# A change to a kernel

A Trainium2 kernel in raw Bass. Each change is traced through the code before it is run; then its result is given, and at the end why.

## The inputs

From the reference program:

~~~python
D_MODEL = 1024
BATCH = 1
SEQ = 256
DEPTH = 2
CHUNK = 64
N_MIXERS = 3
ALPHA = (2.0 * DEPTH) ** 0.25
BETA = (8.0 * DEPTH) ** -0.25
LN_EPS = 1e-5
RMS_EPS = 1e-6
SC_WIDTH = 3
MLA_HEADS = 8
QK_NOPE = 128
QK_ROPE = 64
V_HEAD = 128
Q_LORA = 3 * D_MODEL // 8
KV_LORA = D_MODEL // 4
ROPE_THETA = 10000.0
Q_BLOCK = 128
CONF_WIDTH = 31
D_FF = 4 * D_MODEL
N_A = len(range(0, DEPTH, N_MIXERS))
N_B = len(range(1, DEPTH, N_MIXERS))
N_C = len(range(2, DEPTH, N_MIXERS))
N_A_LAYERS = DEPTH // 2
N_B_LAYERS = DEPTH - N_A_LAYERS
EPS = 1e-6
D_RNN = D_MODEL
RG_HEADS = 4
RG_BLOCK = D_RNN // RG_HEADS
CONV_W = 4
RG_C = 8.0
HEAD_DIM = 128
N_HEADS = D_MODEL // HEAD_DIM
D_ATT = N_HEADS * HEAD_DIM
MOBA_BLOCK = 256
MOBA_TOPK = 3
Q_CHUNK = 16
NEG_INF = -1e30
_drawn_inputs = setup_inputs
def setup_inputs(seed=0):
    out = dict(first_inputs(seed))
    for name, value in second_inputs(seed + 1).items():
        if name != "x":
            out[name + "_2"] = value
    return out
def setup_inputs(seed=0):
    import zlib
    import numpy as np
    out = dict(_drawn_inputs(seed))
    spreads = {}
    factors = {'mla_g_q': 8.0,
     'mla_g_kv': 8.0,
     'mla_w_uk': 2.856,
     'norm_g_2': 8.0,
     'rg_conv_b_2': 7.553,
     'rg_b_a_2': 8.0,
     'rg_b_x_2': 8.0,
     'kv_norm_g_2': 8.0,
     'kv_mod_b_2': 8.0,
     'final_norm_g_2': 2.82}
    for name, (base, spread) in spreads.items():
        noise = np.random.default_rng([zlib.crc32(name.encode()), seed]).standard_normal(out[name].shape)
        drawn = base * np.exp(spread * noise) if base else spread * noise
        out[name] = jnp.asarray(drawn.astype(out[name].dtype))
    for name, factor in factors.items():
        out[name] = (out[name] * factor).astype(out[name].dtype)
    return out
~~~

## The kernel

This version passes the check below. Parts that the changes do not touch are left out, as marked.

~~~python
from contextlib import ExitStack
import concourse.bass as bass
import numpy as np
from concourse import mybir
F32 = mybir.dt.float32
F32R = mybir.dt.float32r
ALU = mybir.AluOpType
ACT = mybir.ActivationFunctionType
AXX = mybir.AxisListType.X
P = 128
SEQ, D, D_FF = 256, 1024, 4096
TB = SEQ // P
KT = D // P
HEADS = 8
NOPE, ROPE = 128, 64
Q_LORA, KV_LORA = 384, 256
QT, CT = Q_LORA // P, KV_LORA // P
# ... lines 18 to 29 left out
AHEAD = 4
# ... lines 31 to 38 left out
    def add(phase, kind, n, cols=PIECE):
# ... lines 40 to 86 left out
    return phase in ("ff0", "ff1") and (kind == "up" and g >= 2 or kind == "down" and g == FFG - 1)
# ... lines 88 to 95 left out
STREAM = stream_table()
AT = {item: n for n, item in enumerate(STREAM)}
# ... lines 98 to 133 left out
NORMS = ("init", "ln0", "ln1", "ln2", "rs1", "rs2kv")
TR = {key: n for n, key in enumerate((name, b, q) for name in NORMS for b in range(TB) for q in range(2))}
SCALED = ("rs1", "rs2kv")
PARTS = {name: 4 if name in SCALED else 2 for name in NORMS}
# ... lines 138 to 140 left out
    for phase, groups in GROUPS.items():
        t.extend((phase, g, b) for g in range(groups - TAIL[phase]) for b in range(TB if phase != "mo" else 1))
# ... lines 143 to 150 left out
def last_unit(phase, kind, n):
    if kind == "up":
# ... lines 153 to 158 left out
SQUARES = {"rs1": 2 * TB, "rs2": 2 * TB, "rs3": TB + len(LAST)}
ROOTS = {"ln0": TB, "ln1": TB, "latent": 2 * TB, "ln2": TB, "ln3": 2 * TB, "rs2": TB, "rs3": TB}
HIDDEN = {"sc": MXG, "ff0": FFG, "ff1": FFG, "rg": MXG}
SIGNALS = {
    "relu": {"ff0": FFG, "ff1": FFG},
    "hidden_high": HIDDEN,
    "hidden_low": {p: n - FILL * (p in ("ff0", "ff1")) for p, n in HIDDEN.items()},
    "token_hidden": {"ff0": FILL, "ff1": FILL},
    "turned": {"ff0": FILL, "ff1": FILL},
# ... lines 168 to 171 left out
    "z_ready": {"rs1": 2 * TB, "rs2": 2 * TB},
    "xT_high": {p: TB * PARTS[p] for p in NORMS},
    "xT_low": {p: TB * PARTS[p] for p in NORMS},
    "staged_0": {p: 2 * TB for p in SCALED},
# ... lines 176 to 184 left out
def nth(signal, phase, i=0):
    count = 0
    if signal == "rstd_ready":
        phase, i = {"ln3": ("ln3", 2 * i), "rs1": ("ln3", 2 * i + 1)}.get(phase, (phase, i))
    for p, n in SIGNALS[signal].items():
        if p == phase:
            return count + i + 1
        count += n
    raise KeyError((signal, phase))
COL_WIDTHS = {"mod_b": 2 * NMOD, "norm_g0": KT, "norm_g1": KT, "kv_g": KT,
# ... lines 195 to 201 left out
MOD = {name: KT * n for n, name in enumerate(["shift0", "scale0", "gate0", "shift1", "scale1", "gate1",
                                              "kv_shift", "kv_scale"])}
def build(nc, weights, gates_in, x_in, cols_in, consts_in, rows_in, out):
    with ExitStack() as ctx:
        def sb(name, shape, dt=F32):
            return ctx.enter_context(nc.sbuf_tensor(name, shape, dt))
# ... lines 208 to 214 left out
        stage = sb("stage", [P, 2, 512])
        rows = sb("rows", [P, 2, D])
        consts = sb("consts", [P, 2 * P + 2 * SEQ])
        ones = sb("ones", [P, P])
# ... lines 219 to 230 left out
        kT_f, area_f = flat(kT), flat(area)
        c_row, c_half = kT_f[:, 1024:], area_f[:, 1024:]
# ... lines 233 to 243 left out
        def col(name, n=0):
            return cols[:, COL[name] + n:COL[name] + n + 1]
        def colrange(name, n=KT, start=0):
            return cols[:, COL[name] + start:COL[name] + start + n]
        def mcol(name, n):
            return modcol[:, MOD[name] + n:MOD[name] + n + 1]
        def mrange(name):
            return modcol[:, MOD[name]:MOD[name] + KT]
        Y = [[ctx.enter_context(nc.psum_tensor(f"Y{b}{h}", [P, 512], F32)) for h in range(2)] for b in range(TB)]
        bank = [ctx.enter_context(nc.psum_tensor(f"bank{n}", [P, 512], F32)) for n in range(PBANKS)]
        modulation = {"rs1": (lambda kt: A0[:, kt:kt + 1], lambda kt: mcol("shift0", kt)),
                      "rs2kv": (lambda kt: AK[:, kt:kt + 1], lambda kt: mcol("kv_shift", kt)),
                      "rs2": (lambda kt: A1[:, kt:kt + 1], lambda kt: mcol("shift1", kt))}
        def tok(b):
            return slice(b * P, (b + 1) * P)
        def sem(name):
            return ctx.enter_context(nc.semaphore(name))
        raw_in = [sem(f"raw_in{n}") for n in range(RAW)]
        half_high, half_low = sem("half_high"), sem("half_low")
        w_high_ready = sem("w_high_ready")
        raw_done = sem("raw_done")
        product = sem("product")
        transposed = sem("transposed")
        summed = sem("summed")
        evacuated = [sem(f"evacuated{n}") for n in range(PBANKS)]
        latent = sem("latent")
        c_in, c_tanh, mod_ready = sem("c_in"), sem("c_tanh"), sem("mod_ready")
        S = {name: sem(name) for name in SIGNALS}
        relu, hidden_high, hidden_low = S["relu"], S["hidden_high"], S["hidden_low"]
        x_in_done = [sem(f"x_in_done{b}") for b in range(TB)]
        part_in = [sem(f"part_in{n}") for n in range(3)]
        ident_in_done, consts_in_done, cols_in_done = sem("ident_in_done"), sem("consts_in_done"), sem("cols_in_done")
        gain_in, shift_in, key_turn_in = sem("gain_in"), sem("shift_in"), sem("key_turn_in")
        ones_ready, lam_exp_in, lam_exp = sem("ones_ready"), sem("lam_exp_in"), sem("lam_exp")
        prm_ready, columns_ready = sem("prm_ready"), sem("columns_ready")
        kpe_ready, lora_ready, lora_high, lora_low, rope_ready = sem("kpe_ready"), sem("lora_ready"), sem("lora_high"), sem("lora_low"), sem("rope_ready")
        crossed_ready, scored = sem("crossed_ready"), sem("scored")
        u_ready, conv_ready = sem("u_ready"), sem("conv_ready")
        gates_in_done = [sem(f"gates_in_done{n}") for n in range(2)]
        gate_tanh, decay_ready, ratio_ready, root_ready = sem("gate_tanh"), sem("decay_ready"), sem("ratio_ready"), sem("root_ready")
        square_ready, rg_hidden = sem("square_ready"), sem("rg_hidden")
        gated_ready, scan_ready = sem("gated_ready"), sem("scan_ready")
        dve_chain, pool_chain = sem("dve_chain"), sem("pool_chain")
        touched, gained = sem("touched"), sem("gained")
        last_scaled = [sem(f"last_scaled{h}") for h in range(2)]
        last_half, final_gain, out_ready, out_done = sem("last_half"), sem("final_gain"), sem("out_ready"), sem("out_done")
        def bank_of(*key):
            return bank[UN[key] % PBANKS]
        def last_bank(c0, c1, unit):
            return unit("last")[:, 0:c1 - c0] if c1 == D else Y[1][c0 // 512][:, 0:c1 - c0]
        def await_product(eng, *key):
            eng.wait_ge(product, UN[key] + 1)
        def u_bank(g):
            return Y[g // 2][g % 2]
# ... lines 298 to 301 left out
        def await_transposed(eng, *key):
            eng.wait_ge(transposed, TR[key] + 1)
# ... lines 304 to 319 left out
        area_v = area_f.rearrange("p (b n) -> p b n", b=TB)
# ... lines 321 to 325 left out
        def score_tile(phase, h, b):
            if phase == "mla":
                return bank_of(phase, "S", h)[:, 0:P] if b == 0 else Y[1][h % 2][:, 0:SEQ]
# ... lines 329 to 331 left out
        def nth_score(phase, h, b):
            pair = (h - h % GT, h - h % GT + 1)
            return nth("row_max", phase, TB * pair[0] + score_order(phase, pair).index((h, b)))
# ... lines 335 to 340 left out
        def _(sp):
# ... lines 342 to 353 left out
            for s, (kind, n) in enumerate(STREAM):
                if s >= RAW:
                    sp.wait_ge(raw_done, s - RAW + 1)
# ... lines 357 to 366 left out
                which = {("sc", "down", 0): 0, ("ff0", "up", 8): 1, ("ff1", "up", 0): 2, ("ff1", "up", 8): 3}.get(key)
# ... lines 368 to 370 left out
                if key == ("rg", "u", 3):
                    await_transposed(sp, "rs1", TB - 1, 1)
# ... lines 373 to 398 left out
        def _(pe):
# ... lines 400 to 409 left out
            def await_piece(n):
                pe.wait_ge(raw_done, AT["w", n] + 1)
            def await_xT(phase, b, kt):
                tiles_of_part = KT // PARTS[phase]
                if kt % tiles_of_part == 0:
                    pe.wait_ge(S["xT_low"], nth("xT_low", phase, PARTS[phase] * b + kt // tiles_of_part))
            def await_high(phase, b, kt):
                tiles_of_part = KT // PARTS[phase]
                if kt % tiles_of_part == 0:
                    pe.wait_ge(S["xT_high"], nth("xT_high", phase, PARTS[phase] * b + kt // tiles_of_part))
# ... lines 420 to 442 left out
            def up(n, key, tile0=0, kts=KT, xh=xT_h, xl=xT_l):
# ... lines 444 to 496 left out
            def turn_pair(phase, b):
                pe.wait_ge(S["token_hidden"], nth("token_hidden", phase, b))
# ... lines 499 to 502 left out
            def turn(phase, g):
                pe.wait_ge(S["token_hidden"], nth("token_hidden", phase, g))
# ... lines 505 to 526 left out
            def down(phase, g, b, th=hT_h, tl=hT_l, inside=lambda: None):
# ... lines 528 to 531 left out
                if th is hT_h:
# ... lines 533 to 535 left out
                    else:
                        pe.wait_ge(hidden_low, nth("hidden_low", phase, g - FILL * (phase in ("ff0", "ff1"))))
# ... lines 538 to 563 left out
            def transposes(name, src, signal=None, blocks=range(TB), z_name=None):
                for b in blocks:
                    for q in range(2):
                        if signal:
                            pe.wait_ge(S[signal], nth(signal, name, 2 * b + q))
                        if z_name:
                            pe.wait_ge(S["z_ready"], nth("z_ready", z_name, 2 * b + (1 if (z_name, b) == ("rs1", 1) else q)))
# ... lines 571 to 574 left out
            def feed_forward(phase, fresh, early=None):
# ... lines 576 to 583 left out
                up_block(first[2], PI[phase, "up", 2], 1, fresh).then_inc(product, 1)
# ... lines 585 to 592 left out
            def gate_row(layer, n):
                dst = open_unit("gate", layer, n)
                pe.wait_ge(columns_ready, 2 * layer + n + 1)
                repeated = area_f if layer == 0 else rows[:, 1, :]
                in_order("gate", layer, n)
                for i in range(4):
                    t = 4 * n + i
                    last = nc.tensor.transpose(dst[:, i * P:(i + 1) * P], repeated[:, t * P:(t + 1) * P], ident)
                last.then_inc(product, 1)
# ... lines 602 to 660 left out
            def keep_busy(dst, rhs, times):
                for _ in range(times):
                    mm(dst[:, 0:rhs.shape[-1]], ones[:, :], rhs, start=True, stop=True)
            idle_bank = bank[PBANKS - 1]
            pe.wait_ge(ones_ready, 1)
            keep_busy(idle_bank, ones[:, :], 10)
# ... lines 667 to 670 left out
            keep_busy(idle_bank, ones[:, :], 5)
            for g in range(MXG):
                for kind in "ChB":
                    up(PI["sc", kind, g], ("sc", kind, g))
# ... lines 675 to 679 left out
            def latent_kv(b):
# ... lines 681 to 684 left out
                token_major(Y[b][1][:, 0:KV_LORA], i, KT, KV_LORA, 0, KV_LORA, b, xT_h, xT_l, True, True).then_inc(latent, 1)
            def latent_q(b, n):
                i, width = PI["mla", "dq", n], Q_LORA + ROPE
                await_piece(i)
                last = token_major(Y[b][0][:, 0:width], i, KT // 2, width, 0, width, b, xT_h[:, 4 * n:4 * n + 4, :],
# ... lines 690 to 719 left out
            for n in range(4):
                up(PI["mla", "uk", 0], ("mla", "k", n), 2 * n, CT, *ckv)
# ... lines 722 to 750 left out
            feed_forward("ff1", "ln2")
            pe.wait_ge(ones_ready, 1)
            def turn_input(g):
                await_evacuated(pe, "rg", "u", g)
                for t in range(GT):
                    for b in range(TB):
                        last = nc.tensor.transpose(u_bank(g)[:, t * SEQ + b * P:t * SEQ + (b + 1) * P],
                                                   buf_a[:, g, b * SEQ + t * P:b * SEQ + (t + 1) * P], ident)
                last.then_inc(u_ready, 1)
            inputs = [open_unit("rg", "u", g) for g in range(2)]
            transposes("rs1", z, blocks=[0], z_name="rs1")
            quarter = [range(0, KT // 2), range(KT // 2, KT)]
            for kt in range(0, KT, 2):
                for g in range(2):
                    high_tokens(inputs[g], PI["rg", "u", g], 0, "rs1", range(kt, kt + 2))
                for g in range(2):
                    low_tokens(inputs[g], PI["rg", "u", g], 0, "rs1", range(kt, kt + 2))
            transposes("rs1", z, blocks=[1], z_name="rs1")
            for n in range(2):
                gate_row(0, n)
            in_order("rg", "u", 0)
            up_block(inputs[0], PI["rg", "u", 0], 1, "rs1").then_inc(product, 1)
            in_order("rg", "u", 1)
            up_block(inputs[1], PI["rg", "u", 1], 1, "rs1", quarter[0])
            turn_input(0)
            up_block(inputs[1], PI["rg", "u", 1], 1, "rs1", quarter[1]).then_inc(product, 1)
            def input_tile(g, t, part=range(KT)):
                n = PI["rg", "u", g]
                await_piece(n)
                dst = u_bank(g)[:, t * SEQ:(t + 1) * SEQ]
# ... lines 781 to 801 left out
            for g in range(1, MXG + 1):
# ... lines 803 to 807 left out
                if g - 1 in GATE_FIRST:
                    up(PI["rg", "g", g - 1], ("rg", "g", g - 1))
                for kind in "ax":
                    gate_product(kind, g - 1)
                if g - 1 not in GATE_FIRST:
                    up(PI["rg", "g", g - 1], ("rg", "g", g - 1))
# ... lines 814 to 817 left out
            def moba_values(b, n, between=lambda: None):
                dst = open_unit("mo", "v", b, n)
                for i in range(2):
# ... lines 821 to 824 left out
                    for pair in (range(4 * i, 4 * i + 2), range(4 * i + 2, 4 * i + 4)):
                        for kt in pair:
# ... lines 827 to 830 left out
                        for kt in pair:
# ... lines 832 to 839 left out
            for n in range(2):
                gate_row(1, n)
# ... lines 842 to 845 left out
            for g in range(MXG):
                up(PI["mo", "k", g], ("mo", "k", g))
# ... lines 848 to 889 left out
        def _(pool):
# ... lines 891 to 895 left out
            nc.gpsimd.memset(ones[:, :], 1.0).then_inc(ones_ready, 1)
# ... lines 897 to 902 left out
                                                     RMS_EPS * D, ALU.add, ALU.add))
                        nc.gpsimd.tensor_tensor(rstd[:, b:b + 1], ve[:, b:b + 1], minus_half[:, 0:1], ALU.pow)\
                            .then_inc(S["rstd_ready"], 1)
                    else:
                        pool.wait_ge(S["var_ready"], nth("var_ready", name, b))
                        root(slice(b, b + 1), mv[:, b, 1:2], LN_EPS)
            def root(n, src, epsilon):
                link(nc.gpsimd.tensor_scalar(ve[:, n], src, 1.0, epsilon, ALU.mult, ALU.add))
                nc.gpsimd.tensor_tensor(rstd[:, n], ve[:, n], minus_half[:, 0:n.stop - n.start], ALU.pow)\
                    .then_inc(S["rstd_ready"], 1)
            def repeated_columns(layer, n):
                dst = area_f if layer == 0 else rows[:, 1, :]
                for i in range(4):
                    t = 4 * n + i
                    last = nc.gpsimd.tensor_scalar(dst[:, t * P:(t + 1) * P], ones[:, :], mcol(f"gate{layer}", t), None, ALU.mult)
                last.then_inc(columns_ready, 1)
            pool.wait_ge(ident_in_done, 16)
            roots("ln0")
            roots("ln1")
            for b in range(TB):
# ... lines 923 to 925 left out
                    root(slice(n, n + 1), msq[:, n:n + 1], RMS_EPS)
            roots("ln2")
            def first_low(name, part):
                pool.wait_ge(S["xT_high"], nth("xT_high", name, part))
                pool.wait_ge(S["xT_low"], nth("xT_low", name, part) - 1)
                q, c = part // 2, part % 2 * 2 * P
                nc.gpsimd.tensor_tensor(xT_l[:, 2 * part:2 * part + 2, tok(0)],
                                        stage[:, q, c:c + 2 * P].rearrange("p (t s) -> p t s", t=2),
                                        xT_h[:, 2 * part:2 * part + 2, tok(0)].bitcast(F32), ALU.subtract)\
                    .then_inc(S["xT_low"], 1)
            roots("ln3", "rs1", blocks=[0])
            pool.wait_ge(mod_ready, 1)
            repeated_columns(0, 0)
            first_low("rs1", 0)
            roots("ln3", blocks=[1])
            for part in (1, 2, 3):
                first_low("rs1", part)
            roots("rs1", blocks=[1])
            repeated_columns(0, 1)
            pool.wait_ge(rg_hidden, MXG)
            for n in range(2):
                repeated_columns(1, n)
            roots("rs2", blocks=[0])
            for part in (1, 2, 3):
                first_low("rs2kv", part)
            roots("rs2", blocks=[1])
            roots("rs3", blocks=[0])
            pool.wait_ge(S["squares"], nth("squares", "rs3", 3))
            link(nc.gpsimd.tensor_scalar(last_sums[:, 0:1], ssum[:, 2:3], ssum[:, 3:4], RMS_EPS * D, ALU.add, ALU.add))
# ... lines 955 to 958 left out
        def _(act):
# ... lines 960 to 965 left out
            def split_ahead(key, ahead=AHEAD):
                while done[0] < len(PIECES) and done[0] <= PI[key] + ahead:
                    n = done[0]
                    s = AT["w", n]
                    if n == 1:
                        part_high(2, 1, 0, PIECE // 2)
                    act.wait_ge(raw_in[s % RAW], 16 * (s // RAW + 1))
                    if n >= RING:
                        await_piece_used(act, n - RING)
                    start = PIECE // 2 if n <= 1 else 0
                    nc.scalar.copy(w_high[:, n % RING, start:COLS[n]], raw[:, s % RAW, start:COLS[n]]).then_inc(w_high_ready, 1)
                    done[0] += 1
# ... lines 978 to 991 left out
            def norm_transposed(name, blocks=range(TB)):
                for b in blocks:
                    for q in range(2):
                        await_transposed(act, name, b, q)
                        src = Y[b][q][:, :].rearrange("p (t s) -> p t s", t=4)
                        nc.scalar.copy(xT_h[:, 4 * q:4 * q + 4, tok(b)], src).then_inc(S["xT_high"], 1)
            def rms_squares(name, source, b):
                for h in range(2):
                    cut = slice(h * 512, (h + 1) * 512)
                    act.wait_ge(S["x_ready"], nth("x_ready", source, 2 * b + h))
                    squared = rows[:, 0, cut] if (name, b) == ("rs3", 0) else z[:, b, cut]
                    nc.scalar.activation(squared, x[:, b, cut], ACT.Square, accum_out=ssum[:, 2 * b + h:2 * b + h + 1])\
# ... lines 1004 to 1009 left out
            def stage_two(b, q, pair, gain, shift):
                for i in (2 * pair, 2 * pair + 1):
                    last = nc.scalar.activation(stage[:, q, i * P:(i + 1) * P], Y[b][q][:, i * P:(i + 1) * P],
                                                ACT.Identity, scale=gain(4 * q + i), bias=shift(4 * q + i))
                last.then_inc(S[f"staged_{q}"], 1)
            def staged_high(name, b, q, pair):
                act.wait_ge(S[f"staged_{q}"], nth(f"staged_{q}", name, 2 * b + pair))
                t0 = 4 * q + 2 * pair
                nc.scalar.copy(xT_h[:, t0:t0 + 2, tok(b)], stage[:, q, 2 * pair * P:(2 * pair + 2) * P].rearrange("p (t s) -> p t s", t=2))\
                    .then_inc(S["xT_high"], 1)
            def scaled_transposed(name, b, gain, shift):
                await_transposed(act, name, b, 0)
                earlier = nth("xT_low", name, PARTS[name] * b) - 1
                if earlier > 0:
                    act.wait_ge(S["xT_low"], earlier)
                for pair in range(2):
                    stage_two(b, 0, pair, gain, shift)
                    staged_high(name, b, 0, pair)
                for pair in range(2):
                    staged_high(name, b, 1, pair)
            def scaled_alone(name, b, gain, shift):
                for q in range(2):
                    await_transposed(act, name, b, q)
                    for pair in range(2):
                        stage_two(b, q, pair, gain, shift)
                        staged_high(name, b, q, pair)
            def queries_high(b):
                gain, shift = modulation["rs2"]
                act.wait_ge(S["xT_low"], nth("xT_low", "rs2kv", PARTS["rs2kv"] * TB - 1))
                for i in range(4):
                    last = nc.scalar.activation(stage[:, b, i * P:(i + 1) * P], Y[b][0][:, i * P:(i + 1) * P],
                                                ACT.Identity, scale=gain(i), bias=shift(i))
                last.then_inc(S["staged_0"], 1)
                act.wait_ge(S["staged_0"], len(SCALED) * 2 * TB + b + 1)
                nc.scalar.copy(hT_h[:, 0:4, tok(b)], stage[:, b, :].rearrange("p (t s) -> p t s", t=4)).then_inc(S["queries_high"], 1)
# ... lines 1045 to 1049 left out
            def feed_forward(phase):
                turned_high(phase, 0)
                split_ahead((phase, "up", 0))
                for g in range(1, FFG):
                    if g >= FILL:
                        split_ahead((phase, "up", g))
                    await_product(act, phase, g)
                    if g >= 2:
                        if g - 2 < FILL:
                            act.wait_ge(S["token_hidden"], nth("token_hidden", phase, g - 2))
# ... lines 1060 to 1064 left out
                    if g == FILL - 1:
                        split_ahead((phase, "up", g))
# ... lines 1067 to 1069 left out
            def exponentials(phase, heads):
# ... lines 1071 to 1073 left out
                for h, b in order:
                    act.wait_ge(S["row_max"], nth_score(phase, h, b if phase == "mla" else TB - 1))
                    keys, c = (b + 1) * P, TB * (h % 2) + b
                    last = nc.scalar.activation(buf_a[:, h % 2, b * SEQ:b * SEQ + keys], score_tile(phase, h, b),
                                                ACT.Exp, bias=nmx[:, c:c + 1], accum_out=rsum[:, c:c + 1])
                    if (h, b) == [pair for pair in order if pair[0] == h][-1]:
# ... lines 1080 to 1087 left out
            def outputs_high(phase, heads):
                for h in heads:
# ... lines 1090 to 1094 left out
                    src = bank_of(phase, "O", h)[:, 0:SEQ] if phase == "mla" else stage[:, h % 2, 0:SEQ]
                    nc.scalar.copy(th[:, t, :], src).then_inc(S["o_high"], 1)
            def tanh_of_c(n):
                act.wait_ge(c_in, 16 * n)
                nc.scalar.activation(c_half, c_row, ACT.Tanh, scale=0.5).then_inc(c_tanh, 1)
            norm_transposed("init", [0])
            await_transposed(act, "init", 1, 0)
            nc.scalar.copy(xT_h[:, 0:4, tok(1)], Y[1][0][:, :].rearrange("p (t s) -> p t s", t=4)).then_inc(S["xT_high"], 1)
            part_high(0, 0, 0, 512)
            await_transposed(act, "init", 1, 1)
            nc.scalar.copy(xT_h[:, 4:8, tok(1)], Y[1][1][:, :].rearrange("p (t s) -> p t s", t=4)).then_inc(S["xT_high"], 1)
# ... lines 1106 to 1121 left out
            nc.scalar.activation(prm[:, 7, :], prm[:, 6, :], ACT.Exp, scale=-1.0).then_inc(lam_exp, 1)
# ... lines 1123 to 1131 left out
            def latent_high(kind, b):
                await_evacuated(act, "mla", kind, b)
                t0, kts, src = (QT, CT, buf_b[:, 1, b * CT * P:(b + 1) * CT * P]) if kind == "tkv" else (0, QT, stage[:, b, 0:QT * P])
# ... lines 1135 to 1185 left out
            first_relu("ff1")
            norm_transposed("ln2", [1])
            feed_forward("ff1")
            split_ahead(("ff1", "down", FFG - 1), 4)
            rms_squares("rs1", "ln3", 0)
            rms_scale("rs1", 0)
            act.wait_ge(prm_ready, 1)
            scaled_alone("rs1", 0, *modulation["rs1"])
            rms_squares("rs1", "ln3", 1)
            rms_scale("rs1", 1, [0])
            scaled_transposed("rs1", 1, *modulation["rs1"])
            thg = rows[:, 1, 0:512]
            def gate_tanhs(i, n, kind, half_bias):
                await_product(act, "rg", kind, i)
                for t in range(GT):
                    kt = GT * i + t
                    last = nc.scalar.activation(area_f[:, n * 512 + t * SEQ:n * 512 + (t + 1) * SEQ],
                                                bank_of("rg", kind, i)[:, t * SEQ:(t + 1) * SEQ], ACT.Tanh,
                                                scale=0.5, bias=half_bias[:, kt:kt + 1])
                last.then_inc(evacuates("rg", kind, i), 1)
            def gate_copied(n):
# ... lines 1207 to 1218 left out
            def output_gate(i):
# ... lines 1220 to 1222 left out
                nc.scalar.activation(thg, bank_of("rg", "g", i)[:, :], ACT.Tanh, scale=0.5).then_inc(gate_tanh, 1)
            for i in range(MXG):
# ... lines 1225 to 1230 left out
                for t in range(GT):
                    kt = GT * i + t
                    c4, src = C4[:, kt:kt + 1], area_f[:, t * SEQ:(t + 1) * SEQ]
                    nc.scalar.activation(stage[:, 0, t * SEQ:(t + 1) * SEQ], src, ACT.Exp, scale=c4, bias=c4)
                    last = nc.scalar.activation(area_f[:, 1024 + t * SEQ:1024 + (t + 1) * SEQ], src, ACT.Tanh, scale=c4, bias=c4)
                last.then_inc(decay_ready, 1)
                act.wait_ge(decay_ready, i + 1)
                nc.scalar.activation(area_f[:, 1536:2048], stage[:, 0, :], ACT.Square).then_inc(square_ready, 1)
                gate_tanhs(i, 1, "x", HBX)
                act.wait_ge(ratio_ready, i + 1)
                nc.scalar.activation(area_f[:, 1024:1536], stage[:, 1, :], ACT.Sqrt, scale=-0.25).then_inc(root_ready, 1)
# ... lines 1242 to 1253 left out
            scaled_transposed("rs2kv", 0, *modulation["rs2kv"])
# ... lines 1255 to 1260 left out
            scaled_transposed("rs2kv", 1, *modulation["rs2kv"])
# ... lines 1262 to 1278 left out
            for g in range(MXG + 1):
# ... lines 1280 to 1282 left out
                if g < MXG:
# ... lines 1284 to 1296 left out
                    nc.scalar.activation(stage[:, :, SEQ:], bank_of("mo", "g", g)[:, :].rearrange("p (t s) -> p t s", t=2),
                                         ACT.Tanh, scale=0.5).then_inc(gate_tanh, 1)
# ... lines 1299 to 1317 left out
        def _(dve):
            chain = [0]
            done = [0]
            tt, ts, stt = nc.vector.tensor_tensor, nc.vector.tensor_scalar, nc.vector.scalar_tensor_tensor
# ... lines 1322 to 1330 left out
            def split_ahead(key, ahead=AHEAD, mods=0):
                stop = AT["w", min(PI[key] + ahead, len(PIECES) - 1)] + mods
                assert all(kind == "mod" for kind, _ in STREAM[stop - mods + 1:stop + 1])
                while done[0] <= stop:
                    s = done[0]
                    kind, n = STREAM[s]
                    slot = raw[:, s % RAW, :]
                    if kind == "w":
                        start = PIECE // 2 if n <= 1 else 0
                        if n == 1:
                            part_low(2, 1, 0, start)
                        dve.wait_ge(w_high_ready, n + 1)
                        tt(w_low[:, n % RING, start:COLS[n]], slot[:, start:COLS[n]], f32(w_high[:, n % RING, start:COLS[n]]),
                           ALU.subtract).then_inc(raw_done, 1)
                    else:
                        dve.wait_ge(raw_in[s % RAW], 16 * (s // RAW + 1))
                        for t in range(2):
                            part = slot[:, t * D:(t + 1) * D]
                            last = stt(out=part, in0=part, scalar=0.5, in1=c_row, op0=ALU.mult, op1=ALU.mult,
                                       accum_out=modcol[:, 2 * n + t:2 * n + t + 1])
                        last.then_inc(raw_done, 1)
                    done[0] += 1
# ... lines 1353 to 1372 left out
            def layer_norm_sums(name, phase, b):
                dve.wait_ge(summed, DN[phase, GROUPS[phase] - 1, b] + 1)
                residual = [marked(stt(out=Y[b][h][:, :], in0=x[:, b, h * 512:(h + 1) * 512], scalar=ALPHA,
                                       in1=Y[b][h][:, :], op0=ALU.mult, op1=ALU.add)) for h in range(2)]
                for h in range(2):
                    dve.wait_ge(dve_chain, residual[h])
                    last = nc.vector.bn_stats(stats[:, b, 6 * h:6 * h + 6], Y[b][h][:, :])
# ... lines 1380 to 1382 left out
            def layer_norm_apply(name, b, between=lambda: None):
                n = int(name[2])
                dve.wait_ge(gain_in, 16 * (n + 1))
                centred = [marked(stt(out=Y[b][h][:, :], in0=Y[b][h][:, :], scalar=mv[:, b, 0:1],
# ... lines 1387 to 1390 left out
                for h in range(2):
                    dve.wait_ge(dve_chain, centred[h])
                    stt(out=x[:, b, h * 512:(h + 1) * 512], in0=Y[b][h][:, :], scalar=rstd[:, b:b + 1],
                        in1=rows[:, 1, h * 512:(h + 1) * 512], op0=ALU.mult, op1=ALU.add).then_inc(S["x_ready"], 1)
            def gated_residual(phase, layer, b):
# ... lines 1396 to 1401 left out
                for h in range(2):
                    gated.append(marked(stt(out=Y[b][h][:, :], in0=Y[b][h][:, :], scalar=1.0,
                                            in1=gate[:, h * 512:(h + 1) * 512], op0=ALU.mult, op1=ALU.mult)))
                for h in range(2):
                    cut = slice(h * 512, (h + 1) * 512)
                    dve.wait_ge(dve_chain, gated[h])
                    stt(out=x[:, b, cut], in0=x[:, b, cut], scalar=1.0, in1=Y[b][h][:, :],
                        op0=ALU.mult, op1=ALU.add).then_inc(S["x_ready"], 1)
            def staged_low(name, b, part):
                dve.wait_ge(S["xT_high"], nth("xT_high", name, PARTS[name] * b + part))
                q, c = part // 2, part % 2 * 2 * P
                tt(xT_l[:, 2 * part:2 * part + 2, tok(b)], stage[:, q, c:c + 2 * P].rearrange("p (t s) -> p t s", t=2),
                   f32(xT_h[:, 2 * part:2 * part + 2, tok(b)]), ALU.subtract).then_inc(S["xT_low"], 1)
            def split_transposed(name, b, gain, shift, parts=range(4)):
                await_transposed(dve, name, b, 1)
                for pair in range(2):
                    for i in (2 * pair, 2 * pair + 1):
                        last = ts(stage[:, 1, i * P:(i + 1) * P], Y[b][1][:, i * P:(i + 1) * P], gain(4 + i), shift(4 + i),
                                  ALU.mult, ALU.add)
                    last.then_inc(S["staged_1"], 1)
                    if pair in parts:
                        staged_low(name, b, pair)
                for part in (2, 3):
                    if part in parts:
                        staged_low(name, b, part)
                if parts == range(4):
                    dve.wait_ge(S["xT_low"], nth("xT_low", name, PARTS[name] * b + 3))
            def low_transposed(name, b):
                for q in range(2):
                    dve.wait_ge(S["xT_high"], nth("xT_high", name, 2 * b + q))
                    tt(xT_l[:, 4 * q:4 * q + 4, tok(b)], Y[b][q][:, :].rearrange("p (t s) -> p t s", t=4),
                       f32(xT_h[:, 4 * q:4 * q + 4, tok(b)]), ALU.subtract).then_inc(S["xT_low"], 1)
            def modulation_parameters():
                tt(modcol[:, :], modcol[:, :], colrange("mod_b", 2 * NMOD), ALU.add).then_inc(mod_ready, 1)
                dve.wait_ge(mod_ready, 1)
                for dst, scale, gain in ((A0, "scale0", "norm_g0"), (A1, "scale1", "norm_g1"), (AK, "kv_scale", "kv_g")):
                    last = stt(out=dst, in0=mrange(scale), scalar=1.0, in1=colrange(gain), op0=ALU.add, op1=ALU.mult)
                link(last)
                ts(prm[:, 0:3, :], prm[:, 0:3, :], float(D) ** 0.5, None, ALU.mult).then_inc(prm_ready, 1)
                dve.wait_ge(prm_ready, 1)
            def layer_norms(name, phase, before, between, after):
                last_piece = (phase, "down", GROUPS[phase] - 1)
                split_ahead(last_piece, before)
# ... lines 1445 to 1453 left out
                    split_ahead(last_piece, after)
                low_transposed(name, 1)
            def squared(phase, g):
                dve.wait_ge(relu, nth("relu", phase, g))
                if 2 <= g < FILL + 2:
                    dve.wait_ge(S["turned"], nth("turned", phase, g - 2))
                stt(out=buf_b[:, g % 2, :], in0=bank_of(phase, g)[:, :], scalar=0.0, in1=buf_a[:, g % 2, :],
                    op0=ALU.max, op1=ALU.mult).then_inc(S["token_hidden"] if g < FILL else evacuates(phase, g), 1)
            def feed_forward(phase):
                turned_low(phase, 0)
                split_ahead((phase, "up", 0), AHEAD)
                squared(phase, 1)
                squared(phase, 2)
                turned_low(phase, 1)
                split_ahead((phase, "up", 0), AHEAD, 1)
                split_ahead((phase, "up", 2), AHEAD, 0)
                for g in range(FILL, FFG):
                    split_ahead((phase, "up", g), AHEAD)
                    squared(phase, g)
                    if g == FILL:
                        turned_low(phase, g - 1)
# ... lines 1475 to 1477 left out
            def softmax(phase, heads):
# ... lines 1479 to 1490 left out
                for h in heads:
# ... lines 1492 to 1494 left out
                    for b in range(TB):
                        p = buf_a[:, h % 2, b * SEQ:b * SEQ + (b + 1) * P]
                        ts(p, p, rinv[:, c + b:c + b + 1], None, ALU.mult).then_inc(S["probs"], 1)
            def outputs_low(phase, heads):
                for h in heads if phase == "mo" else ():
                    await_product(dve, phase, "O", h)
                    stt(out=stage[:, h % 2, 0:SEQ], in0=bank_of(phase, "O", h)[:, 0:SEQ], scalar=0.5, in1=o_gate(h),
                        op0=ALU.mult, op1=ALU.mult).then_inc(evacuates(phase, "O", h), 1)
                for h in heads:
# ... lines 1504 to 1508 left out
                    else:
                        tt(tl[:, t, :], stage[:, h % 2, 0:SEQ], f32(th[:, t, :]), ALU.subtract).then_inc(S["o_low"], 1)
            low_transposed("init", 0)
            for q in range(2):
                dve.wait_ge(S["xT_high"], nth("xT_high", "init", 2 + q))
                tt(xT_l[:, 4 * q:4 * q + 4, tok(1)], Y[1][q][:, :].rearrange("p (t s) -> p t s", t=4),
                   f32(xT_h[:, 4 * q:4 * q + 4, tok(1)]), ALU.subtract).then_inc(S["xT_low"], 1)
# ... lines 1516 to 1520 left out
            def softplus_of_lambda():
                lam, r2, s, d, poly, s2 = colrange("lam"), prm[:, 8, :], prm[:, 9, :], prm[:, 10, :], prm[:, 11, :], prm[:, 5, :]
                ts(HBA, colrange("rg_ba"), 0.5, None, ALU.mult)
                link(ts(HBX, colrange("rg_bx"), 0.5, None, ALU.mult))
                dve.wait_ge(lam_exp, 1)
                e = prm[:, 7, :]
                link(ts(d, e, 2.0, None, ALU.add))
# ... lines 1528 to 1530 left out
                link(ts(poly, s2, 1.0 / 15, None, ALU.mult))
# ... lines 1532 to 1534 left out
                link(ts(r2, r2, -2.0 * RG_C / 4, None, ALU.mult))
# ... lines 1536 to 1539 left out
            link(ts(r2, lam, -1.0, 0.0, ALU.mult, ALU.max))
            link(ts(prm[:, 7, :], lam, 0.0, None, ALU.max))
            tt(prm[:, 6, :], prm[:, 7, :], r2, ALU.add).then_inc(lam_exp_in, 1)
            ch = area_f[:, 0:GT * (SEQ + 2)].rearrange("p (t s) -> p t s", t=GT)
            conv = area_f[:, 1024:1536].rearrange("p (t s) -> p t s", t=GT)
            link(nc.vector.memset(ch[:, :, 0:2], 0.0))
            for g in range(MXG):
# ... lines 1547 to 1554 left out
                for t in range(GT):
                    last = ts(conv[:, t, :], ch[:, t, 2:2 + SEQ], col("sc_w", 2 * KT + GT * g + t), None, ALU.mult)
                link(last)
                for k in (1, 0):
                    for t in range(GT):
                        last = stt(out=conv[:, t, :], in0=ch[:, t, k:k + SEQ], scalar=col("sc_w", k * KT + GT * g + t),
# ... lines 1561 to 1564 left out
                tt(buf_b[:, g % 2, :], bank_of("sc", "B", g)[:, :], area_f[:, 1024:1536], ALU.mult).then_inc(evacuates("sc", "B", g), 1)
                hidden_low_of("sc", g)
            layer_norms("ln0", "sc", 2, FILL, lambda: squared("ff0", 0))
# ... lines 1568 to 1570 left out
            def latent_squares(i, b):
                n, src = TB * i + b, Y[b][0][:, 0:Q_LORA] if i else Y[b][1][:, 0:KV_LORA]
# ... lines 1573 to 1577 left out
            def latent_normed(i, b):
                n, src = TB * i + b, Y[b][0][:, 0:Q_LORA] if i else Y[b][1][:, 0:KV_LORA]
                await_rstd("latent", 2 * b + i)
                ts((cqn if i else ckvn)[:, b, :], src, rstd[:, n:n + 1], None, ALU.mult).then_inc(lora_ready, 1)
            def latent_gained(i, b):
                kts, gain, unit = (QT, "g_q", ("mla", "tq", b)) if i else (CT, "g_kv", ("mla", "tkv", b))
                dst = stage[:, b, 0:QT * P] if i else buf_b[:, 1, b * CT * P:(b + 1) * CT * P]
                await_product(dve, *unit)
                for kt in range(kts):
                    last = ts(dst[:, kt * P:(kt + 1) * P], bank_of(*unit)[:, kt * P:(kt + 1) * P], col(gain, kt), None, ALU.mult)
                last.then_inc(evacuates(*unit), 1)
            def latent_low(i, b):
                dve.wait_ge(lora_high, 2 * b + i + 1)
                t0, kts, src = (0, QT, stage[:, b, 0:QT * P]) if i else (QT, CT, buf_b[:, 1, b * CT * P:(b + 1) * CT * P])
                tt(hT_l[:, t0:t0 + kts, tok(b)], src.rearrange("p (t s) -> p t s", t=kts), f32(hT_h[:, t0:t0 + kts, tok(b)]),
                   ALU.subtract).then_inc(lora_low, 1)
            def rope_key(b):
                k, half = Y[b][0][:, Q_LORA:Q_LORA + ROPE], ROPE // 2
# ... lines 1596 to 1606 left out
            def rope(g):
# ... lines 1608 to 1610 left out
                scale = float(NOPE + ROPE) ** -0.5
                stt(out=area[:, 5, :], in0=src[:, 0:SEQ], scalar=scale, in1=cosT, op0=ALU.mult, op1=ALU.mult).then_inc(evacuates(*key), 1)
                link(stt(out=area[:, 6, :], in0=area[:, 7, :], scalar=scale, in1=sinT, op0=ALU.mult, op1=ALU.mult))
# ... lines 1614 to 1645 left out
            layer_norms("ln2", "mla", 2, FILL, lambda: squared("ff1", 0))
            silu_of_c(2)
            feed_forward("ff1")
            split_ahead(("ff1", "down", FFG - 1), 3)
            layer_norm_sums("ln3", "ff1", 0)
            layer_norm_apply("ln3", 0)
            modulation_parameters()
            layer_norm_sums("ln3", "ff1", 1)
            layer_norm_apply("ln3", 1)
            await_rstd("rs1", 1)
            ts(z[:, 1, 512:], x[:, 1, 512:], rstd[:, 1:2], None, ALU.mult).then_inc(S["z_ready"], 1)
            dve.wait_ge(S["xT_low"], nth("xT_low", "rs1", 3))
            split_transposed("rs1", 1, *modulation["rs1"])
            split_ahead(("ff1", "down", FFG - 1), 4)
            hs = rows[:, 1, 512:1024]
            def convolved(g):
                uc, u = kT[:, 2 * (g % 2):2 * (g % 2) + 2, :], u_bank(g)
                dve.wait_ge(u_ready, g + 1)
                for t in range(GT):
                    kt = GT * g + t
                    last = ts(uc[:, t, :], u[:, t * SEQ:(t + 1) * SEQ], col("rg_w", 3 * KT + kt), col("rg_cb", kt), ALU.mult, ALU.add)
                link(last)
                for k in (2, 1, 0):
                    late = 3 - k
                    for t in range(GT):
                        last = stt(out=uc[:, t, late:], in0=u[:, t * SEQ:(t + 1) * SEQ - late],
                                   scalar=col("rg_w", k * KT + GT * g + t), in1=uc[:, t, late:], op0=ALU.mult, op1=ALU.add)
# ... lines 1673 to 1681 left out
            for i in range(MXG):
                uc = kT_f[:, (i % 2) * 512:(i % 2 + 1) * 512]
                sg = kT_f[:, 1024 + (i % 2) * 512:1024 + (i % 2 + 1) * 512]
                th_x, th_l, ratio = area_f[:, 512:1024], area_f[:, 1024:1536], stage[:, 1, :]
# ... lines 1686 to 1693 left out
                stt(out=ratio, in0=area_f[:, 1536:2048], scalar=1.0, in1=th_l, op0=ALU.add, op1=ALU.mult).then_inc(ratio_ready, 1)
# ... lines 1695 to 1700 left out
                for t in range(GT):
                    last = nc.vector.tensor_tensor_scan(hs[:, t * SEQ:(t + 1) * SEQ], stage[:, 0, t * SEQ:(t + 1) * SEQ],
# ... lines 1703 to 1717 left out
            split_transposed("rs2kv", 0, *modulation["rs2kv"], [0])
            gated_residual("rg", 0, 1)
            split_ahead(("rg", "down", MXG - 1), 4)
            dve.wait_ge(S["xT_low"], nth("xT_low", "rs2kv", 3))
            split_transposed("rs2kv", 1, *modulation["rs2kv"])
            def queries_staged(b):
                gain, shift = modulation["rs2"]
                for i in range(4):
                    last = ts(buf_a[:, b, i * P:(i + 1) * P], Y[b][1][:, i * P:(i + 1) * P], gain(4 + i), shift(4 + i), ALU.mult, ALU.add)
                last.then_inc(S["queries_staged"], 1)
            def queries_low(b):
                for q, (t0, t1, src) in enumerate(((0, 4, stage[:, b, :]), (4, 6, buf_a[:, b, 0:2 * P]))):
# ... lines 1730 to 1744 left out
            for g in range(MXG + 1):
# ... lines 1746 to 1748 left out
                if g < MXG:
# ... lines 1750 to 1753 left out
                    stt(out=q_all[:, t0:t0 + GT, :], in0=stage[:, :, SEQ:], scalar=1.0,
# ... lines 1755 to 1784 left out
            ts(x[:, 1, 0:512], z[:, 1, 0:512], rstd[:, 1:2], None, ALU.mult).then_inc(last_scaled[0], 1)
# ... lines 1786 to 1821 left out
def pack_weights(i):
    mod = np.concatenate([i["mod_w_2"][0], i["mod_w_2"][1], i["kv_mod_w_2"]], axis=1)
# ... lines 1824 to 1869 left out
~~~

## The check

Each version is built for the chip and then run in the instruction-level simulator with its race detector on. The run must end, and the outputs must be finite and agree with the reference within bounds. A version can fail by a data race, a semaphore race, a deadlock, NaN or inf, wrong values, a read of memory that it has not written, or a refusal by the build. The simulator fills memory that was never written with NaN and refuses most reads of bytes that still belong to an earlier tile.

## Change 1, to the kernel above

~~~diff
--- before.py
+++ after.py
@@ -285,6 +285,7 @@
         gated_ready, scan_ready = sem("gated_ready"), sem("scan_ready")
         dve_chain, pool_chain = sem("dve_chain"), sem("pool_chain")
         touched, gained = sem("touched"), sem("gained")
+        second_staged = sem("second_staged")
         last_scaled = [sem(f"last_scaled{h}") for h in range(2)]
         last_half, final_gain, out_ready, out_done = sem("last_half"), sem("final_gain"), sem("out_ready"), sem("out_done")
         def bank_of(*key):
@@ -759,6 +760,7 @@
                 last.then_inc(u_ready, 1)
             inputs = [open_unit("rg", "u", g) for g in range(2)]
             transposes("rs1", z, blocks=[0], z_name="rs1")
+            gate_row(0, 0)
             quarter = [range(0, KT // 2), range(KT // 2, KT)]
             for kt in range(0, KT, 2):
                 for g in range(2):
@@ -766,8 +768,7 @@
                 for g in range(2):
                     low_tokens(inputs[g], PI["rg", "u", g], 0, "rs1", range(kt, kt + 2))
             transposes("rs1", z, blocks=[1], z_name="rs1")
-            for n in range(2):
-                gate_row(0, n)
+            gate_row(0, 1)
             in_order("rg", "u", 0)
             up_block(inputs[0], PI["rg", "u", 0], 1, "rs1").then_inc(product, 1)
             in_order("rg", "u", 1)
@@ -910,6 +911,13 @@
                 link(nc.gpsimd.tensor_scalar(ve[:, n], src, 1.0, epsilon, ALU.mult, ALU.add))
                 nc.gpsimd.tensor_tensor(rstd[:, n], ve[:, n], minus_half[:, 0:n.stop - n.start], ALU.pow)\
                     .then_inc(S["rstd_ready"], 1)
+            def raw_columns():
+                pool.wait_ge(S["token_hidden"], nth("token_hidden", "ff1", 0))
+                pool.wait_ge(raw_done, AT["mod", MOD["gate0"] // 2 + KT // 2 - 1] + 1)
+                for t in range(KT):
+                    last = nc.gpsimd.tensor_scalar(area_f[:, t * P:(t + 1) * P], ones[:, :], mcol("gate0", t),
+                                                   col("mod_b", MOD["gate0"] + t), ALU.mult, ALU.add)
+                last.then_inc(columns_ready, 2)
             def repeated_columns(layer, n):
                 dst = area_f if layer == 0 else rows[:, 1, :]
                 for i in range(4):
@@ -933,15 +941,14 @@
                                         stage[:, q, c:c + 2 * P].rearrange("p (t s) -> p t s", t=2),
                                         xT_h[:, 2 * part:2 * part + 2, tok(0)].bitcast(F32), ALU.subtract)\
                     .then_inc(S["xT_low"], 1)
+            raw_columns()
             roots("ln3", "rs1", blocks=[0])
-            pool.wait_ge(mod_ready, 1)
-            repeated_columns(0, 0)
             first_low("rs1", 0)
             roots("ln3", blocks=[1])
             for part in (1, 2, 3):
                 first_low("rs1", part)
             roots("rs1", blocks=[1])
-            repeated_columns(0, 1)
+            pool.wait_ge(mod_ready, 1)
             pool.wait_ge(rg_hidden, MXG)
             for n in range(2):
                 repeated_columns(1, n)
@@ -1193,7 +1200,17 @@
             scaled_alone("rs1", 0, *modulation["rs1"])
             rms_squares("rs1", "ln3", 1)
             rms_scale("rs1", 1, [0])
-            scaled_transposed("rs1", 1, *modulation["rs1"])
+            gain, shift = modulation["rs1"]
+            await_transposed(act, "rs1", 1, 0)
+            act.wait_ge(S["xT_low"], nth("xT_low", "rs1", PARTS["rs1"]) - 1)
+            nc.scalar.activation(stage[:, 0, 0:P], Y[1][0][:, 0:P], ACT.Identity, scale=gain(0), bias=shift(0))\
+                .then_inc(S["staged_0"], 1)
+            act.wait_ge(second_staged, 1)
+            staged_high("rs1", 1, 0, 0)
+            stage_two(1, 0, 1, gain, shift)
+            staged_high("rs1", 1, 0, 1)
+            for pair in range(2):
+                staged_high("rs1", 1, 1, pair)
             thg = rows[:, 1, 0:512]
             def gate_tanhs(i, n, kind, half_bias):
                 await_product(act, "rg", kind, i)
@@ -1432,6 +1449,7 @@
                     tt(xT_l[:, 4 * q:4 * q + 4, tok(b)], Y[b][q][:, :].rearrange("p (t s) -> p t s", t=4),
                        f32(xT_h[:, 4 * q:4 * q + 4, tok(b)]), ALU.subtract).then_inc(S["xT_low"], 1)
             def modulation_parameters():
+                dve.wait_ge(columns_ready, 2)
                 tt(modcol[:, :], modcol[:, :], colrange("mod_b", 2 * NMOD), ALU.add).then_inc(mod_ready, 1)
                 dve.wait_ge(mod_ready, 1)
                 for dst, scale, gain in ((A0, "scale0", "norm_g0"), (A1, "scale1", "norm_g1"), (AK, "kv_scale", "kv_g")):
@@ -1655,6 +1673,9 @@
             await_rstd("rs1", 1)
             ts(z[:, 1, 512:], x[:, 1, 512:], rstd[:, 1:2], None, ALU.mult).then_inc(S["z_ready"], 1)
             dve.wait_ge(S["xT_low"], nth("xT_low", "rs1", 3))
+            gain, shift = modulation["rs1"]
+            await_transposed(dve, "rs1", 1, 0)
+            ts(stage[:, 0, P:2 * P], Y[1][0][:, P:2 * P], gain(1), shift(1), ALU.mult, ALU.add).then_inc(second_staged, 1)
             split_transposed("rs1", 1, *modulation["rs1"])
             split_ahead(("ff1", "down", FFG - 1), 4)
             hs = rows[:, 1, 512:1024]
~~~

### Trace

1. Hunks in order.
- H1: new semaphore `second_staged`.
- H2, H3 (PE): `gate_row(0, 0)` moves ahead of the `high_tokens`/`low_tokens` loop; `gate_row(0, 1)` stays. Touches `area_f[:, 0:1024]`, a `bank`, `columns_ready`, `product`.
- H4, H5 (Pool): new `raw_columns()` writes `area_f[:, 0:1024]` from raw `modcol` and `cols`, adds 2 to `columns_ready`. Both `repeated_columns(0, n)` go; the `mod_ready` wait moves later.
- H6 (ACT): block 1 of "rs1" is inlined; ACT writes `stage[:, 0, 0:P]` only for pair 0, then waits on `second_staged`.
- H7 (DVE): `modulation_parameters` waits `columns_ready >= 2`.
- H8 (DVE): new `ts` from `Y[1][0][:, P:2 * P]` to `stage[:, 0, P:2 * P]`, increments `second_staged`.

2. `columns_ready` counts. The value goes 0 to 2 in one increment, then 3 and 4 from layer 1. PE waits `2 * layer + n + 1`: 1, 2, 3, 4. DVE waits 2. Only Pool increments, and the waits for 1 and 2 are both met by the one jump, which covers all eight tiles t = 0..7. The Trainium skill, "Trainium Kernel Development and Optimization", says compute semaphores increment by 1; it does not say that the build refuses 2. This stays an open but unshown refusal.

3. `raw_columns` inputs. Value: `ones * modcol + mod_b`, the same sum that DVE's in-place `tt(modcol, modcol, mod_b)` gave before. Is `modcol` read before that add? DVE's add now sits behind `dve.wait_ge(columns_ready, 2)`, so gate0 receives the bias once. Is gate0 written? `MOD["gate0"]` = 16, columns 16..23. Piece n writes `modcol[:, 2 * n + t]`, so pieces 8..11; the wait names `AT["mod", 8 + 3]` = piece 11, plus 1, and DVE increments `raw_done` once per stream item. The count fits. Both pointer scalars are fp32 in SBUF, legal for GpSimd. The wait that orders Pool after the `cols` DMA is not printed; DVE reads `cols` in the "sc" phase, long before piece 11's increment.

4. Earlier users of `area_f[:, 0:1024]`. The MLA phase uses `area`; `c_half` is `area_f[:, 1024:]`, outside the range. The new guard is `token_hidden` for ("ff1", 0), incremented by `squared("ff1", 0)` inside `layer_norms("ln2", ...)`, after the MLA output projection. The last readers of the view `area_v` are left out. The printed lines show no overlap.

5. Deadlock through H7? Pool's `raw_columns` follows `roots("ln2")` and needs `token_hidden` and piece 11, both from DVE. The old `modulation_parameters` already added to all of `modcol` at this point, so every mod piece precedes it on DVE. `layer_norm_apply("ln3", 0)` needs Pool's `roots("ln3", ...)`, now behind `raw_columns`; piece 11 is split in `feed_forward` or the `split_ahead` before `layer_norm_sums("ln3", "ff1", 0)`, as far as printed. No cycle appears. Layer 1's columns read biased `modcol` behind the moved `pool.wait_ge(mod_ready, 1)`.

6. `gate_row(0, 0)` earlier. It opens unit ("gate", 0, 0) after `inputs` were opened and increments `product` before ("rg", "u", 0) does. In the old order it also came after both `open_unit("rg", "u", g)` and before `in_order("rg", "u", 0)`, and no printed `product` increment lies between the two positions. The sequence gate 0, gate 1, u 0, u 1 is unchanged, so `await_product` values hold. Its bank is a third live bank, as it was before.

7. `staged_0` counts. Old block 1: two increments. New: one from the single activation, one from `stage_two(1, 0, 1, ...)`. `staged_high("rs1", 1, 0, 0)` waits `nth("staged_0", "rs1", 2)` = 3; block 0 gave 2, the activation gives 3. Pair 1 waits 4. The totals for "rs2kv" and `queries_high` are unchanged. The copy reads `stage[:, 0, 0:2P]`; the second half is covered by `act.wait_ge(second_staged, 1)`. DVE's `staged_low("rs1", 1, 0)` reads it after `xT_high`, which follows that wait.

8. DVE's write to `stage[:, 0, P:2P]` against block 0's readers. Pool's `first_low` reads it; DVE waits `nth("xT_low", "rs1", 3)`, Pool's fourth increment, each of which followed ACT's `xT_high` copy. That closes the write-after-read.

9. PSUM tensor `Y[1][0]`: shape [128, 512] fp32, 2 KiB per partition, one whole bank. Old division for block 1: ACT read only `Y[1][0]` (q = 0) and DVE only `Y[1][1]`. New accesses:
- ACT: `activation(stage[:, 0, 0:P], Y[1][0][:, 0:P], ...)` behind `await_transposed(act, "rs1", 1, 0)` and `xT_low >= nth("xT_low", "rs1", 4) - 1`.
- DVE: `ts(stage[:, 0, P:2 * P], Y[1][0][:, P:2 * P], ...)` behind `nth("xT_low", "rs1", 3)` and `await_transposed(dve, "rs1", 1, 0)`.
With base = 4 norms × 2 × 2 = 16, ACT waits 16 + 5 − 1 = 20 and DVE waits 16 + 4 = 20. Both wait `transposed >= TR["rs1", 1, 0] + 1` = 16 + 2 + 1 = 19. The two engines are released by the same two conditions.

10. Does any line order these two reads? `act.wait_ge(second_staged, 1)` stands after ACT's activation, not before it. DVE does not wait on `staged_0` before its `ts`. Looking backwards, ACT's preceding `rms_scale` feeds PE through `z_ready`, and DVE's preceding `ts` into `z[:, 1, 512:]` does likewise; neither orders one read against the other. Both cover all 128 partitions, so all four quadrants of one bank, at columns 0:128 and 128:256. The Trainium skill, "PSUM — Partial Sum Buffer", states that two engines on one bank and quadrant at once collide, ScalarE read with VectorE read included, and that disjoint columns do not help. These two instructions are unordered on every schedule and start almost together: a PSUM bank conflict.

11. Remaining accesses to that bank. ACT's `stage_two(1, 0, 1, ...)` reads columns 256:512 after the `second_staged` wait, so after DVE's read. DVE's later reads in block 1 of "rs1" are of `Y[1][1]`. PE's later write through `u_bank(2)` = `Y[1][0]` is guarded in lines left out; DVE's read precedes ACT's `xT_high` increments, so it falls under the same chain as ACT's reads.

12. Weighing. Steps 3 to 8 close as far as printed. The increment of 2 in step 2 would come first if the build refused it, but no printed line shows that. The unordered ACT and DVE reads of bank `Y[1][0]` in steps 9 and 10 are present on every schedule. The forecast is a PSUM bank conflict reported by the race detector at block 1 of "rs1".

Verdict before the run: it fails with a data race (chance of passing: 17 in 100).

### Result

The version failed with a data race.

~~~text
PsumBankConflict: PSUM bank conflict (core 0): Activation READ(Y10) and the earlier DVE READ(Y10) both use PSUM bank 2, partitions 0-31, and nothing orders them: the earlier instruction is DVE instruction #496 and engine Activation is only synchronized with DVE instructions through #495.
Prior Instruction I-8081 : DVE TensorScalarPtr wait:S[transposed]>=19 out=[dt.float32@stage_set+128:[[1024, 128], [1, 128]]] in=[dt.float32@Y10_set+128:[[512, 128], [1, 128]], dt.float32@prm_set+1:[[96, 128], [1, 1]], dt.float32@modcol_set+1:[[64, 128], [1, 1]]] op0=AluOpType.mult reverse0=False op1=AluOpType.add reverse1=False apply_transpose=False is_tensor_scalar_addr=False is_scalar_tensor_tensor=False is_tensor_tensor_scan=False negate_second_output=False  update:S[second_staged]++1
Current Instruction I-6746 : ACT Activation wait:S[xT_low]>=20 out=[dt.float32@stage_set:[[1024, 128], [1, 128]]] in=[dt.float32@Y10_set:[[512, 128], [1, 128]], dt.float32@modcol_set:[[64, 128], [1, 1]], dt.float32@prm_set:[[96, 128], [1, 1]], 0] func=ActivationFunctionType.Identity  update:S[staged_0]++1
~~~

## Trying a fix

Steps 9 and 10 found it: Activation I-6746 (`xT_low>=20`) and DVE #496, I-8081 (`transposed>=19`), both read `Y10`, bank 2; ACT knows DVE only through #495. The existing `second_staged` wait, moved before the activation, supplies order without another wait and keeps the split.

~~~diff
--- before.py
+++ after.py
@@ -1204,7 +1204,7 @@
             await_transposed(act, "rs1", 1, 0)
             act.wait_ge(S["xT_low"], nth("xT_low", "rs1", PARTS["rs1"]) - 1)
+            act.wait_ge(second_staged, 1)
             nc.scalar.activation(stage[:, 0, 0:P], Y[1][0][:, 0:P], ACT.Identity, scale=gain(0), bias=shift(0))\
                 .then_inc(S["staged_0"], 1)
-            act.wait_ge(second_staged, 1)
             staged_high("rs1", 1, 0, 0)
             stage_two(1, 0, 1, gain, shift)
~~~

The increment of `second_staged` comes when DVE's `ts` completes, so both ACT reads of `Y[1][0]` follow DVE's. No count changes. A cycle is unlikely: DVE's `ts` needs block 0's `xT_low` and the transpose, for which ACT has already issued its work. The main risk is a later fault, hidden so far, from the early `gate_row` or `raw_columns`, whose neighbours are partly left out. Chance of passing: 85 in 100.

The patched version passed the check.

The pass confirms the cure: all of ACT's reads of `Y[1][0]` in block 1 of "rs1" now follow DVE's `ts`, and no cycle arose. They are three instructions, not two as the try says: the single activation, and the two in `stage_two(1, 0, 1, gain, shift)`, which already stood behind the wait before the patch. It was not run on a chip. The divided staging stays; what goes is the overlap of ACT's first activation with that `ts`. The printed code shows no second place to mend. `raw_columns` and the early `gate_row(0, 0)` passed only as part of the whole, not alone.

## Why change 1 failed

The rule of step 10, from the Trainium skill, "PSUM — Partial Sum Buffer", decides the case. Before the change the division was by bank: in block 1 ACT's `scaled_transposed` read `Y[1][0]` and DVE's `split_transposed` read `Y[1][1]`.

A chip would be harmed where the two reads overlap in time: by that page, overlapping reads raise `PSUM_COLLISION` and mostly return wrong data.

The trace in hindsight. Steps 9 and 10 decided it, and both hold.

The doubt of step 2 is settled: the build accepted `then_inc(columns_ready, 2)`, since the simulator ran. The failing run reached block 1 of "rs1" and reported no earlier race on `raw_columns`.

Steps 3, 4, 5, 6 and 11 rested partly on left-out lines: the `cols` wait, the MLA readers of `area`, the position of piece 11, the bank that `open_unit` gives, and the guard on `u_bank(2)`. The patched version keeps all of these parts of the change and ran to the end without a race or a deadlock, so the check found no fault in them, the accesses of step 11 beyond the first failure included.

To carry over. When work on a PSUM tile is split between engines, map each access, read or write, to its bank and quadrants. Where accesses of two engines share a bank and a quadrant, check that waits, direct or through other engines, make one of them start only after the other has completed, in either order; a wait that stands after both does not help. Disjoint columns of one bank are no separation, even for two reads.
